# A change to a kernel

A Trainium2 kernel in raw Bass. Each change is traced through the code before it is run; then its result is given, and at the end why.

## The inputs

From the reference program:

~~~python
D_MODEL = 1024
BATCH = 1
SEQ = 256
DEPTH = 1
D_MIX = D_MODEL
D_ATT = D_MIX // 2
ATT_HEAD_DIM = 64
ATT_HEADS = D_ATT // ATT_HEAD_DIM
D_MLSTM = D_MIX - D_ATT
MLSTM_HEADS = 4
MLSTM_HEAD_DIM = D_MLSTM // MLSTM_HEADS
IN_WIDTH = 3 * D_ATT + 4 * D_MLSTM + 2 * MLSTM_HEADS
MOBA_BLOCK = 256
MOBA_TOPK = 3
MOBA_Q_CHUNK = 32
ROPE_THETA = 10000.0
MLSTM_CHUNK = 128
CONV_WIDTH = 4
N_GROUPS = 4
EXPERTS_PER_GROUP = 8
N_EXPERTS = N_GROUPS * EXPERTS_PER_GROUP
TOP_K_EXPERTS = 2
D_EXPERT = 512
MOE_BLOCK_ROWS = 256
NORM_EPS = 1e-6
NEG_INF = -1e30
DEPTH_2 = 2
N_MEM = 256
EPS = 1e-6
SEQ_WIDTH = 2 * D_MODEL
XA_HEADS = 4
XA_HEAD_DIM = D_MODEL // XA_HEADS
XA_WIDTH = XA_HEADS * XA_HEAD_DIM
MIX_WIDTH = SEQ_WIDTH + XA_WIDTH
GLA_HEADS = 4
GLA_DK = (D_MODEL // 2) // GLA_HEADS
GLA_DV = SEQ_WIDTH // GLA_HEADS
GLA_RANK = 16
GLA_TAU = 16.0
GLA_CHUNK = 64
S5_GROUP = 16
S5_GROUPS = SEQ_WIDTH // S5_GROUP
S5_STATE = 64
S5_CHUNK = 128
S5_DT_MIN = 1e-3
S5_DT_MAX = 1e-1
def setup_inputs(seed=0):
    out = dict(first_inputs(seed))
    for name, value in second_inputs(seed + 1).items():
        if name != "x":
            out[name + "_2"] = value
    return out
def setup_inputs(seed=0):
    import zlib
    import numpy as np
    out = dict(_drawn_inputs(seed))
    spreads = {}
    factors = {'norm1_g': 5.428,
     'conv_b': 8.0,
     'attn_out_g': 7.101,
     'mlstm_out_g': 8.0,
     'norm2_g': 3.912,
     'b_rg': 8.0,
     'b_re': 7.808,
     'norm_w_2': 3.109,
     'mem_norm_w_2': 8.0,
     'gla_gate_bias_2': 2.916,
     'gla_out_norm_w_2': 6.811,
     's5_lam_re_2': 200.0,
     's5_b_glu_2': 64.0,
     'final_norm_w_2': 22.489,
     's5_lam_im_2': 25.304,
     's5_log_step_2': 27.68,
     's5_b_re_2': 35.664,
     's5_b_im_2': 35.544,
     's5_c_re_2': 35.08,
     's5_c_im_2': 35.136}
    for name, (base, spread) in spreads.items():
        noise = np.random.default_rng([zlib.crc32(name.encode()), seed]).standard_normal(out[name].shape)
        drawn = base * np.exp(spread * noise) if base else spread * noise
        out[name] = jnp.asarray(drawn.astype(out[name].dtype))
    for name, factor in factors.items():
        out[name] = (out[name] * factor).astype(out[name].dtype)
    return out
~~~

## The kernel

This version passes the check below. Parts that the changes do not touch are left out, as marked.

~~~python
from contextlib import ExitStack
import numpy as np
import concourse.bass as bass
from concourse import mybir
F32 = mybir.dt.float32
F32R = mybir.dt.float32r
BF16 = mybir.dt.bfloat16
I32 = mybir.dt.int32
U32 = mybir.dt.uint32
ALU = mybir.AluOpType
ACT = mybir.ActivationFunctionType
AX = mybir.AxisListType.X
P = 128
TOK = 256
TT = TOK // P
# ... lines 16 to 44 left out
CONSTS, N_CONST = layout(("ident", 128), ("iota64", 2 * SLOTS), ("chunk_tri", 128), ("chunk_suffix", 128),
# ... lines 46 to 62 left out
class Core:
    def __init__(self, nc, ctx, dram):
# ... lines 65 to 75 left out
        self.ps = ctx.enter_context(nc.psum_tensor("ps", [P, 8, 512], F32))
# ... lines 77 to 80 left out
    def sb(self, name, shape, dt=F32, ctx=None):
        return (ctx or self.ctx).enter_context(self.nc.sbuf_tensor(name, shape, dt))
# ... lines 83 to 91 left out
    def c(self, name):
        if name in MIX_CONSTS:
            a, b = MIX_CONSTS[name]
            return self.mix_const[:, a:b]
        a, b = CONSTS[name]
        return self.const[:, a:b]
# ... lines 98 to 137 left out
def turn(k, pe, src, nf, dst, turned):
    for f in range(nf):
        for t in range(TT):
            last = pe.transpose(dst[:, f, t * P:(t + 1) * P], src[:, t, f * P:(f + 1) * P], k.c("ident"))
        last.then_inc(turned, 1)
# ... lines 143 to 183 left out
        return self.piece_done, sum(self.tile(q) is None for q, _o in self.pieces[:self.at[p] + 1])
# ... lines 185 to 188 left out
    w, bank = k.slot(n), banks.bank(p)
# ... lines 190 to 199 left out
def ada_tile(k, banks, pe, m, crep):
# ... lines 201 to 204 left out
    w, bank = k.slot(TILE_OF[p]), banks.bank(p)
    for i in range(2):
        for j in range(4):
            last = pe.matmul(bank[32 * j:32 * j + 32, :], crep[:, 2 * j + i, :], w[:, 2 * j + i, :],
                             start=(i == 0), stop=(i == 1), skip_group_check=True)
# ... lines 210 to 216 left out
        last = pe.matmul(banks.bank(p)[:, f:f + 1], part[:, f * P:(f + 1) * P], k.c("quarters")[:, 0:1],
                         start=True, stop=True)
# ... lines 219 to 224 left out
def stage_mix(k, a):
    nc, d = k.nc, k.dram
    with ExitStack() as ctx:
        sb = lambda n, s, dt=F32: k.sb(n, s, dt, ctx=ctx)
# ... lines 229 to 237 left out
        hs, hr, den = sb("head_ss", [P, TT, 12]), sb("head_rstd", [P, TT, 12]), sb("den", [P, TT, 4, 1])
# ... lines 239 to 278 left out
        qT = lambda h, t: qk_mT[:, h, 3 + t * P:3 + (t + 1) * P]
        kT = lambda h, t: qk_mT[:, 4 + h, 3 + t * P:3 + (t + 1) * P]
        with nc.Block() as block:
# ... lines 282 to 305 left out
            def _(pe):
# ... lines 307 to 320 left out
                for kk in range(KD):
                    for g in range(2):
                        last = pe.matmul(banks.bank("GT")[32 * g:32 * g + 4, 0:TOK], w_gate[:, kk, 4 * g:4 * g + 4],
                                         k.hT[:, kk, :], start=(kk == 0), stop=(kk == KD - 1), skip_group_check=True)
# ... lines 325 to 333 left out
                for t in range(TT):
                    last = pe.transpose(k.ps[:, 4, t * P:(t + 1) * P], q4[:, t * P:(t + 1) * P], k.c("ident"))
# ... lines 336 to 352 left out
                def turn_p(hp):
# ... lines 354 to 356 left out
                    for h in range(2):
                        for kt in range(2):
                            for t in range(TT):
                                last = pe.transpose(tps[:, h, kt, t * P:(t + 1) * P],
                                                    scores[:, hp % 2, h, t, kt * P:(kt + 1) * P], k.c("ident"))
# ... lines 362 to 402 left out
                for h in range(4):
                    for t in range(TT):
                        last = pe.matmul(sps[:, h, t * P:(t + 1) * P], kT(h, t), qT(h, t), start=True, stop=True)
                last.then_inc(s_raw, 1)
                pe.wait_ge(ops_out, 1)
                for h in range(4):
                    last = pe.transpose(k.ps[:, 4, h * P:(h + 1) * P], kT(h, 0), k.c("ident"))
# ... lines 410 to 426 left out
                for h in range(4):
                    last = pe.matmul(quarter(4, h), qT(h, 1), cst[:, h, :], start=True, stop=True)
                last.then_inc(inter_done, 1)
                ada_tile(k, banks, pe, 8, crep)
                def turn_mix(i):
                    pe.wait_ge(mix_ready, i + 1)
                    for f in range(4):
                        for t in range(TT):
                            last = pe.transpose(fm(4, 2)[:, f, t * P:(t + 1) * P],
                                                mix[:, t, (4 * i + f) * P:(4 * i + f + 1) * P], k.c("ident"))
                    last.then_inc(mix_turned, 1)
                def out_half(i):
                    pe.wait_ge(mixT_ready, i + 1)
                    for n in range(N_OUT):
                        k.wait_tile(pe, TILE_OF[f"O{n}"])
                        w = k.slot(TILE_OF[f"O{n}"])
                        for t in range(TT):
                            for kk in range(4 * i, 4 * i + 4):
                                last = pe.matmul(k.ps[:, 2 * n + t, :], mixT[:, kk, t * P:(t + 1) * P], w[:, kk, :],
                                                 start=(kk == 0), stop=(kk == KD - 1), skip_group_check=True)
# ... lines 447 to 541 left out
            def _(pool):
# ... lines 543 to 547 left out
                for i, (heads, width) in enumerate(((slice(0, 8), 64), (slice(8, 12), 128))):
                    pool.wait_ge(squares, i + 1)
                    pool.tensor_scalar(hr[:, :, heads], hs[:, :, heads], 1.0 / width, EPS, ALU.mult, ALU.add)
# ... lines 551 to 556 left out
            def _(dve):
# ... lines 558 to 694 left out
                def head_norm(i, c, width, heads, gain):
                    dve.tensor_tensor(sq[:, :, c:c + 512], mix[:, :, c:c + 512], mix[:, :, c:c + 512], ALU.mult)
                    dve.drain()
                    for t in range(TT):
                        last = dve.tensor_reduce(hs[:, t, heads], sq[:, t, c:c + 512].rearrange("p (h e) -> p h e", e=width),
# ... lines 700 to 798 left out
def stage_route(k, a):
    with ExitStack() as ctx:
        sb = lambda name, s, dt=F32: k.sb(name, s, dt, ctx=ctx)
# ... lines 802 to 817 left out
        (router_in, norm_f_in, summed, rstd_ready, scaled, turned, h_ready, logits, gap_ready, exp_done, chosen_ready, ranked,
         h_turned, part_ready, rest_ready) = (k.sem(n) for n in names)
        with k.nc.Block() as block:
# ... lines 821 to 841 left out
            def _(pe):
# ... lines 843 to 851 left out
                turn(k, pe, xn, KD, tps, turned)
# ... lines 853 to 862 left out
                for t in range(TT):
                    for f in range(KD):
                        last = pe.transpose(k.ps[:, 2 * t + f // 4, (f % 4) * P:(f % 4 + 1) * P],
                                            k.hT[:, f, t * P:(t + 1) * P], k.c("ident"))
# ... lines 867 to 909 left out
            def _(dve):
# ... lines 911 to 917 left out
                dve.wait_ge(turned, KD)
# ... lines 919 to 999 left out
def stage_experts(k, a):
    S2, HALF = 2 * SLOTS, TILE // 2
    with ExitStack() as ctx:
        sb = lambda name, s, dt=F32: k.sb(name, s, dt, ctx=ctx)
# ... lines 1004 to 1022 left out
        with k.nc.Block() as block:
# ... lines 1024 to 1045 left out
            def _(pe):
# ... lines 1047 to 1054 left out
                def turn_selection(b):
                    for t in range(TT):
                        last = pe.transpose(selT_ps[:, t * P:(t + 1) * P], selw[:, b, t, :], k.c("ident"))
                    last.then_inc(selT_done, 1)
                def scatter(b, t, start=False, stop=False):
                    for n, rows in ((0, lower), (1, upper)):
                        last = pe.matmul(acc[:, t, n, :], selT[rows, b, t * P:(t + 1) * P], y[rows, :],
                                         start=start, stop=stop, skip_group_check=True)
                    return last
                pe.sem_inc(done, DONE0)
# ... lines 1065 to 1069 left out
                pe.sem_inc(selT_done, 1)
                with pe.Fori(0, n_pass) as p:
                    with pe.Fori(0, N_EXP // 2) as i:
                        for b in range(2):
# ... lines 1074 to 1094 left out
                            pe.sem_inc(turn_begun, 1)
                            for f in range(4):
                                last = pe.transpose(actT_ps[:, f, :], act_s[:, f * P:(f + 1) * P],
                                                    k.c("ident")[0:SLOTS, 0:SLOTS])
# ... lines 1099 to 1130 left out
            def _(dve):
# ... lines 1132 to 1142 left out
                dve.sem_inc(zeroed, 1)
                dve.sem_inc(y_ready, 1)
                dve.sem_inc(act_ready, 1)
# ... lines 1146 to 1164 left out
def stage_first_end(k, a):
    with ExitStack() as ctx:
# ... lines 1167 to 1169 left out
        x_ready, summed, rstd_ready, x_normed, scaled, turned = (
            k.sem(s) for s in ("moe_added", "end_summed", "end_rstd_ready", "x_normed", "end_scaled", "end_turned"))
        tps = k.ps[:, 0:4, :].rearrange("p b (f t) -> p (b f) t", f=2)
        with k.nc.Block() as block:
            @block.vector
            def _(dve):
# ... lines 1176 to 1188 left out
                for f in range(KD):
                    dve.wait_ge(turned, 2 * (f // 2) + 2)
# ... lines 1191 to 1203 left out
            def _(pe):
                pe.wait_ge(scaled, TT)
                turn(k, pe, xn, KD, tps, turned)
def first_block(k, a):
    with ExitStack() as ctx:
        rows = k.hold_rows(("b_g1", "b_g2"), ctx)
        a |= {
            "logits": k.sb("logits", [P, TT, 36], ctx=ctx),
            "comb": k.sb("comb", [P, TT, N_EXP + 1], ctx=ctx),
            "rank": k.sb("rank", [P, TT, N_EXP + 1], ctx=ctx),
            "passes": k.sb("passes", [P, 1], I32, ctx=ctx),
            "crep": k.sb("crep", [P, KD, 32], ctx=ctx), "part": k.sb("ada_part", [P, 512], ctx=ctx),
            "expert_landed": [[[k.sem(f"expert_landed_{b}_{j}_{h}") for h in range(2)] for j in range(RING)] for b in range(2)],
            "gate_rows_in": rows,
        }
        with ExitStack() as mixing:
            k.mix_const = k.sb("mix_const", [P, N_MIX_CONST], ctx=mixing)
            stage_mix(k, a)
        a["ring2"] = k.sb("ring2", [P, RING, TILE], ctx=ctx)
        a["h2"] = k.sb("h2", [P, TT, 3, D], BF16, ctx=ctx)
        a["norm_f"] = k.sb("norm_f", [P, D], ctx=ctx)
        stage_route(k, a)
        a["moe"] = k.hT[:].rearrange("p f n -> p (f n)").rearrange("p (t d) -> p t d", t=TT)
        stage_experts(k, a)
        stage_first_end(k, a)
OUT_ORDER = {"gla": ((0, 0), (0, 1), (1, 0), (0, 2), (1, 1), (1, 2)), "s5": ((0, 2), (0, 0), (0, 1), (1, 2), (1, 0), (1, 1))}
class OutProjection:
    def __init__(self, k, name, first, zT, base, ctx, sq=None):
        self.k, self.first, self.zT, self.base, self.order = k, first, zT, base, OUT_ORDER[name]
        self.half_done = k.sem(f"{name}_out_half_done")
        self.added = k.sem(f"{name}_out_added")
        self.summed = k.sem(f"{name}_out_squared")
        self.sq = k.sb(f"{name}_out_sq", [P, 512], ctx=ctx) if sq is None else sq
        self.ss = k.sb(f"{name}_out_ss", [P, TT, 2], ctx=ctx)
        self.rstd = k.sb(f"{name}_out_rstd", [P, TT], ctx=ctx)
        self.rstd_ready = k.sem(f"{name}_out_rstd_ready")
    def bank(self, n, t):
        return self.k.ps[:, self.base + 2 * n + t, :]
    def ends(self, i):
        n = self.order[i][0]
        return all(m != n for m, _kb in self.order[i + 1:])
    def pe_tile(self, pe, i):
        k, (n, kb) = self.k, self.order[i]
        first = all(m != n for m, _kb in self.order[:i])
        k.wait_tile(pe, self.first + i)
        w = k.slot(self.first + i)
        for t in range(TT):
            for kk in range(KD):
                last = pe.matmul(self.bank(n, t), self.zT[:, 8 * kb + kk, t * P:(t + 1) * P], w[:, kk, :],
                                 start=(first and kk == 0), stop=(self.ends(i) and kk == KD - 1), skip_group_check=True)
            if self.ends(i) and t == 0:
                last.then_inc(self.half_done, 1)
        last.then_inc(k.tile_done, 1)
    def dve_add(self, dve, n):
        k = self.k
        for t in range(TT):
            if t == 0:
                dve.wait_ge(self.half_done, n + 1)
            else:
                dve.wait_ge(k.tile_done, self.first + max(i for i in range(6) if self.order[i][0] == n) + 1)
            x = k.x[:, t, n * 512:(n + 1) * 512]
            dve.tensor_tensor(x, x, self.bank(n, t), ALU.add).then_inc(self.added, 1)
    def act_squares(self, act, n):
        for t in range(TT):
            act.wait_ge(self.added, 2 * n + t + 1)
            act.activation(self.sq[:], self.k.x[:, t, n * 512:(n + 1) * 512], ACT.Square,
                           accum_out=self.ss[:, t, n:n + 1]).then_inc(self.summed, 1)
            act.drain()
    def pool_rstd(self, pool):
        pool.wait_ge(self.summed, 4)
        pool.tensor_tensor(out=self.rstd[:], in0=self.ss[:, :, 0], in1=self.ss[:, :, 1], op=ALU.add)
        pool.drain()
        rsqrt_mean(self.k, pool, self.rstd[:], self.rstd[:], D).then_inc(self.rstd_ready, 1)
def stage_gla_layer(k, a):
    with ExitStack() as ctx:
        sb = lambda n, s: k.sb(n, s, ctx=ctx)
        w_rank, w_up, rT = sb("w_rank", [P, KD, 16]), sb("w_up", [16, 512]), sb("rT", [16, TOK])
        rows = k.hold_rows(("gla_bias", "gla_out_g"), ctx)
        xqT, kmT, vm = sb("gla_xqT", [P, 8, TOK]), a["kmT"], a["vm"]
        qk, v, qT, kT = sb("gla_qk", [P, TT, 1024]), sb("gla_v", [P, TT, 2048]), sb("qT", [P, 4, TOK]), sb("kT", [P, 4, TOK])
# ... lines 1284 to 1289 stand in the diff
        p = v[:, 0, :].rearrange("p (i m) -> p i m", i=8)
        pT = v[:, 1, :].rearrange("p (h m t) -> p h m t", h=4, m=2)
        lr, li, ls, th, red, redc, t1, t2, ar, ai = (sb(f"s5_{x}", [P, 64]) for x in (
            "lam_re", "lam_im", "log_step", "th", "red", "redc", "t1", "t2", "ar", "ai"))
        ab, ab_T = sb("s5_ab", [P, 2, 64]), sb("s5_ab_rows_sb", [P, P])
        xn, zT = qk, a["zT"]
        out = OutProjection(k, "gla", T_GLA_OUT, zT, 0, ctx, sq=junk)
        names = ("low_rank_in", "gla_half_done", "half_out_dve", "half_out_act", "r_done", "rT_ready", "g_pre", "g_abs_ready",
                 "g_log_ready", "g_ready", "cum_done", "decay_exp_done", "decayed", "gla_turned", "gla_qkT_ready", "att_done",
                 "att_ready", "state_update_done", "state_ready", "o_tile_out", "o_ready", "o_copied", "o_summed",
                 "o_rstd_ready", "o_normed", "o_turned", "gla_z_ready", "xa0_scored", "xa0_max_ready", "xa0_exp_done",
                 "xa0_p_ready", "xa0_turned", "xa0_pT_ready", "xa0_out_done")
        (low_in, half_done, out_dve, out_act, r_done, rT_ready, g_pre, abs_ready, log_ready, g_ready, cum_done, exp_done,
         dec_ready, turned, qkT_ready, att_done, att_ready, upd_done, state_ready, tile_out, o_ready, o_copied, summed,
         rstd_ready, o_normed, o_turned, z_ready, scored, max_ready, xa_exp_done, p_ready, p_turned, pT_ready,
         xa_out) = (k.sem(n) for n in names)
        lam_in, dt_ready, args_ready, trig_ready, ab_ready, ab_turned, ab_copied, ab_out, s5_scaled, s5_turned = (
            k.sem(x) for x in ("lam_in", "dt_ready", "s5_args_ready", "s5_trig_ready", "s5_ab_ready", "s5_ab_turned",
                               "s5_ab_copied", "s5_ab_out", "s5_norm_scaled", "s5_norm_turned"))
        two = lambda b: k.ps[:, b:b + 2, :]
        fm = lambda x: x.rearrange("p b (f t) -> p (b f) t", f=2)
        lo, hi = k.ps[:, 0:4, :], k.ps[:, 4:8, :]
        s_ps = hi.rearrange("p h (t m) -> p (h t) m", t=2)
        t_ps = hi.rearrange("p h (m t) -> p h m t", m=2)
        kinds = ["tm"] * 6 + ["fm"] * 8
        dsts = [qk[:, :, m * 512:(m + 1) * 512] for m in range(2)] + [v[:, :, m * 512:(m + 1) * 512] for m in range(4)]
        dsts += [zT[:, 4 * m:4 * m + 4, :] for m in range(6)] + [xqT[:, 4 * m:4 * m + 4, :] for m in range(2)]
        DVE_HALVES, Z_HALVES, HALVES = 4, range(12, 24), 28
        def half_bank(i):
            bank = k.ps[:, 6 + i % 2, :]
            return bank if kinds[i // 2] == "tm" else bank.rearrange("p (f t) -> p f t", f=2)
        def half_dst(i):
            d, h = dsts[i // 2], i % 2
            return d[:, h, :] if kinds[i // 2] == "tm" else d[:, 2 * h:2 * h + 2, :]
# ... lines 1324 to 1329 stand in the diff
                sp.dma_start(w_rank[:], k.dram["w_rank"]).then_inc(low_in, 16)
                sp.dma_start(w_up[:], k.dram["w_up"]).then_inc(low_in, 16)
                sp.dma_start(*rows).then_inc(low_in, 16)
                for dst, name in ((lr, "lam_re_s"), (li, "lam_im_s"), (ls, "log_step_s")):
                    sp.dma_start(dst[:], k.dram[name]).then_inc(lam_in, 16)
                stream(k, sp, T_GLA, T_S5)
                sp.wait_ge(ab_out, 16)
            @block.tensor
            def _(pe):
                def half(i):
                    m, h = T_GLA + i // 2, i % 2
                    if h == 0:
                        k.wait_tile(pe, m)
                    if i >= 2:
                        pe.wait_ge(out_dve if i - 2 < DVE_HALVES else out_act,
                                   i - 1 if i - 2 < DVE_HALVES else i - 1 - DVE_HALVES)
                    w, bank = k.slot(m), half_bank(i)
                    if kinds[i // 2] == "tm":
                        for kk in range(KD):
                            last = pe.matmul(bank, k.hT[:, kk, h * P:(h + 1) * P], w[:, kk, :],
                                             start=(kk == 0), stop=(kk == KD - 1))
                    else:
                        for f in range(2):
                            for kk in range(KD):
                                last = pe.matmul(bank[:, f, :], w[:, kk, (2 * h + f) * P:(2 * h + f + 1) * P],
                                                 k.hT[:, kk, :], start=(kk == 0), stop=(kk == KD - 1))
# ... lines 1356 to 1376 stand in the diff
                    last = pe.matmul(k.ps[0:16, 2, 0:TOK], w_rank[:, kk, :], k.hT[:, kk, :],
                                     start=(kk == 0), stop=(kk == KD - 1))
                last.then_inc(r_done, 1)
                half(1)
                pe.wait_ge(rT_ready, 1)
                for t in range(TT):
                    last = pe.matmul(k.ps[:, t, :], rT[:, t * P:(t + 1) * P], w_up[:], start=True, stop=True)
                last.then_inc(g_pre, 1)
                half(2)
                half(3)
                half(4)
                pe.wait_ge(g_ready, 1)
                for t in range(TT):
                    pe.matmul(k.ps[:, 2 + t, :], k.c("chunk_tri"), g[:, t, :], start=True, stop=True)
                    pe.matmul(k.ps[:, 4 + t, :], k.c("chunk_suffix"), g[:, t, :], start=True, stop=True)
                    for h in range(4):
                        i = 2 * (4 * t + h)
                        last = pe.matmul(k.ps[:, 0, i:i + 2], g[:, t, h * P:(h + 1) * P], k.c("chunk_ind"),
                                         start=True, stop=True)
                last.then_inc(cum_done, 1)
                half(5)
                half(6)
                half(7)
# ... lines 1400 to 1405 stand in the diff
                    for t in range(TT):
# ... lines 1407 to 1430 stand in the diff
                    pe.wait_ge(o_normed, 1)
                    if r:
                        pe.wait_ge(z_ready, 1)
                    turn(k, pe, v[:, :, r * 1024:(r + 1) * 1024], KD, fm(lo), o_turned)
                    half(22 + r)
                for i in range(24, HALVES):
                    half(i)
                pe.wait_ge(out_act, HALVES - DVE_HALVES)
                for h in range(4):
                    for t in range(TT):
                        for c in range(2):
                            last = pe.matmul(s_ps[:, 2 * h + t, :], xqT[:, 2 * h + c, t * P:(t + 1) * P],
                                             kmT[:, 2 * h + c, :], start=(c == 0), stop=(c == 1))
                last.then_inc(scored, 1)
                pe.wait_ge(z_ready, 2)
                out.pe_tile(pe, 0)
                pe.wait_ge(p_ready, 1)
                for h in range(4):
                    for m in range(2):
                        for t in range(TT):
                            last = pe.transpose(t_ps[:, h, m, t * P:(t + 1) * P], p[:, 2 * h + t, m * P:(m + 1) * P],
                                                k.c("ident"))
                last.then_inc(p_turned, 1)
                out.pe_tile(pe, 1)
                pe.wait_ge(pT_ready, 1)
                for f in range(8):
                    for m in range(2):
                        last = pe.matmul(fm(hi)[:, f, :], vm[:, m, f * P:(f + 1) * P], pT[:, f // 2, m, :],
                                         start=(m == 0), stop=(m == 1))
                last.then_inc(xa_out, 1)
                out.pe_tile(pe, 2)
                pe.wait_ge(z_ready, 3)
                out.pe_tile(pe, 3)
                pe.wait_ge(ab_ready, 1)
                pe.transpose(k.ps[:, 4, 0:P], ab[:].rearrange("p c n -> p (c n)"), k.c("ident")).then_inc(ab_turned, 1)
                out.pe_tile(pe, 4)
                out.pe_tile(pe, 5)
                pe.wait_ge(ab_copied, 1)
                pe.wait_ge(s5_scaled, TT)
                turn(k, pe, xn, KD, fm(hi), s5_turned)
            @block.scalar
            def _(act):
                def take(i):
                    wait_half(act, i)
                    act.activation(half_dst(i), half_bank(i), ACT.Silu if i in Z_HALVES else ACT.Copy).then_inc(out_act, 1)
                act.wait_ge(abs_ready, 1)
                act.activation(lg, lg, ACT.Exp, scale=-1.0)
                act.drain()
                act.activation(lg, lg, ACT.Ln, bias=1.0).then_inc(log_ready, 1)
                take(4)
                act.wait_ge(cum_done, 1)
                act.activation(eq[:], two(2), ACT.Exp)
                act.activation(ek[:], two(2), ACT.Exp, scale=-1.0)
                act.activation(lg, two(4), ACT.Exp)
                act.activation(decay[:], k.ps[:, 0, 0:16], ACT.Exp).then_inc(exp_done, 1)
                for i in range(5, 16):
                    take(i)
                act.wait_ge(o_copied, 1)
                for t in range(TT):
                    for h in range(4):
                        i = 4 * t + h
                        act.activation(junk[:], v[:, t, h * 512:(h + 1) * 512], ACT.Square,
                                       accum_out=ss[:, i:i + 1]).then_inc(summed, 1)
                        act.drain()
                for i in range(16, HALVES):
                    take(i)
                act.wait_ge(max_ready, 1)
                for i in range(8):
                    last = act.activation(p[:, i, :], s_ps[:, i, :], ACT.Exp, bias=mx[:, i:i + 1], scale=1.0 / 16.0,
                                          accum_out=rs[:, i:i + 1])
                last.then_inc(xa_exp_done, 1)
                act.wait_ge(lam_in, 48)
                act.activation(ls[:], ls[:], ACT.Exp).then_inc(dt_ready, 1)
                act.wait_ge(args_ready, 1)
                act.activation(a["decay"][:], a["decay"][:], ACT.Exp)
                act.activation(ai[:], red[:], ACT.Sin)
                act.activation(ar[:], redc[:], ACT.Sin).then_inc(trig_ready, 1)
                act.wait_ge(ab_turned, 1)
                act.activation(ab_T[:], k.ps[:, 4, 0:P], ACT.Copy).then_inc(ab_copied, 1)
                act.wait_ge(ab_copied, 1)
                act.dma_start(k.dram["s5_ab_rows"].rearrange("c n p -> (c n) p"), ab_T[:]).then_inc(ab_out, 16)
                for n in range(2):
                    out.act_squares(act, n)
            @block.gpsimd
            def _(pool):
                pool.wait_ge(summed, 8)
                rsqrt_mean(k, pool, rstd[:], ss[:], 512).then_inc(rstd_ready, 1)
                out.pool_rstd(pool)
            @block.vector
            def _(dve):
                def take(i):
                    wait_half(dve, i)
                    dve.tensor_copy(half_dst(i), half_bank(i)).then_inc(out_dve, 1)
                dve.memset(a["half_pi"][:], float(np.pi / 2))
                take(0)
                dve.wait_ge(r_done, 1)
                dve.tensor_copy(rT[:], k.ps[0:16, 2, 0:TOK]).then_inc(rT_ready, 1)
                take(1)
                dve.wait_ge(g_pre, 1)
                dve.tensor_tensor(g, two(0), bc(k.row("gla_bias"), 1, TT), ALU.add)
                dve.drain()
                dve.scalar_tensor_tensor(out=lg, in0=g, scalar=-1.0, in1=g, op0=ALU.mult, op1=ALU.max).then_inc(abs_ready, 1)
                take(2)
                dve.wait_ge(log_ready, 1)
                dve.scalar_tensor_tensor(out=g, in0=g, scalar=0.0, in1=lg, op0=ALU.min, op1=ALU.subtract)
                dve.drain()
                dve.tensor_scalar(g, g, 1.0 / 16.0, None, ALU.mult).then_inc(g_ready, 1)
                take(3)
                dve.drain()
                dve.wait_ge(exp_done, 1)
                dve.scalar_tensor_tensor(out=q, in0=q, scalar=128 ** -0.5, in1=eq[:], op0=ALU.mult, op1=ALU.mult)
                dve.tensor_tensor(ek[:], key, ek[:], ALU.mult)
# ... lines 1543 to 1571 stand in the diff
                for t in range(TT):
                    for h in range(4):
                        o = v[:, t, h * 512:(h + 1) * 512]
                        i = 4 * t + h
                        last = dve.scalar_tensor_tensor(out=o, in0=o, scalar=rstd[:, i:i + 1], in1=k.row("gla_out_g"),
                                                        op0=ALU.mult, op1=ALU.mult)
                last.then_inc(o_normed, 1)
                for r in range(2):
                    dve.wait_ge(o_turned, KD * (r + 1))
                    dve.wait_ge(out_act, 16 + 4 * r - DVE_HALVES)
                    z = zT[:, 8 * r:8 * r + 8, :]
                    dve.tensor_tensor(z, z, fm(lo), ALU.mult).then_inc(z_ready, 1)
                dve.wait_ge(scored, 1)
                dve.tensor_reduce(mx[:], s_ps[:], AX, ALU.max)
                dve.drain()
                dve.tensor_scalar(mx[:], mx[:], -1.0 / 16.0, None, ALU.mult).then_inc(max_ready, 1)
                dve.wait_ge(xa_exp_done, 1)
                dve.reciprocal(rs[:], rs[:])
                dve.drain()
                for i in range(8):
                    last = dve.tensor_scalar(p[:, i, :], p[:, i, :], rs[:, i:i + 1], None, ALU.mult)
                last.then_inc(p_ready, 1)
                dve.wait_ge(p_turned, 1)
                dve.tensor_copy(pT, t_ps).then_inc(pT_ready, 1)
                dve.wait_ge(xa_out, 1)
                z = zT[:, 16:24, :]
                dve.tensor_tensor(z, z, fm(hi), ALU.mult).then_inc(z_ready, 1)
                dve.wait_ge(dt_ready, 1)
                dve.tensor_tensor(a["decay"][:], lr[:], ls[:], ALU.mult)
                dve.tensor_tensor(th[:], li[:], ls[:], ALU.mult)
                dve.drain()
                range_reduce(dve, red[:], t1[:], th[:])
                dve.drain()
                dve.tensor_scalar(a["turns"][:], red[:], 1.0 / TWO_PI, None, ALU.mult)
                quarter_turn(dve, redc[:], t1[:], red[:]).then_inc(args_ready, 1)
                dve.wait_ge(trig_ready, 1)
                dve.tensor_tensor(ab[:, 0, :], ar[:], a["decay"][:], ALU.mult)
                dve.tensor_tensor(ab[:, 1, :], ai[:], a["decay"][:], ALU.mult)
                dve.tensor_tensor(t1[:], lr[:], lr[:], ALU.mult)
                dve.tensor_tensor(t2[:], li[:], li[:], ALU.mult)
                dve.drain()
                dve.sem_inc(ab_ready, 1)
                dve.tensor_tensor(a["decay"][:], a["decay"][:], a["decay"][:], ALU.mult)
                dve.tensor_scalar(ar[:], ab[:, 0, :], -1.0, None, ALU.add)
                dve.tensor_tensor(t1[:], t1[:], t2[:], ALU.add)
                dve.drain()
                dve.reciprocal(t1[:], t1[:])
                dve.tensor_tensor(th[:], ar[:], lr[:], ALU.mult)
                dve.tensor_tensor(red[:], ab[:, 1, :], li[:], ALU.mult)
                dve.tensor_tensor(redc[:], ab[:, 1, :], lr[:], ALU.mult)
                dve.tensor_tensor(t2[:], ar[:], li[:], ALU.mult)
                dve.drain()
                dve.tensor_tensor(th[:], th[:], red[:], ALU.add)
                dve.tensor_tensor(redc[:], redc[:], t2[:], ALU.subtract)
                dve.drain()
                pairs = lambda x: x.rearrange("p (q j) -> p q j", j=4)
                coef_re, coef_im = a["coef"][:, 0], a["coef"][:, 1]
                dve.tensor_tensor(coef_re[:, :, 0, :], pairs(th[:]), pairs(t1[:]), ALU.mult)
                dve.tensor_tensor(coef_im[:, :, 0, :], pairs(redc[:]), pairs(t1[:]), ALU.mult)
                dve.drain()
                dve.tensor_tensor(pairs(th[:]), coef_re[:, :, 0, :], pairs(ab[:, 0, :]), ALU.mult)
                dve.tensor_tensor(pairs(t2[:]), coef_im[:, :, 0, :], pairs(ab[:, 1, :]), ALU.mult)
                dve.tensor_tensor(pairs(red[:]), coef_re[:, :, 0, :], pairs(ab[:, 1, :]), ALU.mult)
                dve.tensor_tensor(pairs(redc[:]), coef_im[:, :, 0, :], pairs(ab[:, 0, :]), ALU.mult)
                dve.drain()
                dve.tensor_tensor(coef_re[:, :, 1, :], pairs(th[:]), pairs(t2[:]), ALU.subtract)
                dve.tensor_tensor(coef_im[:, :, 1, :], pairs(red[:]), pairs(redc[:]), ALU.add)
                dve.drain()
                dve.tensor_scalar(a["coef"][:, 2:4], a["coef"][:, 0:2], -1.0, None, ALU.mult)
                for n in range(2):
                    out.dve_add(dve, n)
                dve.drain()
                dve.wait_ge(out.rstd_ready, 1)
                for t in range(TT):
                    dve.tensor_scalar(xn[:, t, :], k.x[:, t, :], out.rstd[:, t:t + 1], None, ALU.mult).then_inc(s5_scaled, 1)
                gain = k.col("norm_w_2", 8, KD)
                for f in range(KD):
                    dve.wait_ge(s5_turned, 2 * (f // 2) + 2)
                    dve.tensor_scalar(k.hT[:, f, :], fm(hi)[:, f, :], gain[:, f:f + 1], None, ALU.mult)
def stage_s5_scan(k, a):
    with ExitStack() as ctx:
        sb = lambda name, s: k.sb(name, s, ctx=ctx)
        S = TOK // 2
# ... lines 1655 to 1678 left out
        with k.nc.Block() as block:
# ... lines 1680 to 1730 left out
            def _(pe):
                def half(i):
                    m, h = T_S5 + i // 2, i % 2
                    if h == 0:
                        k.wait_tile(pe, m)
                    if i >= 2:
                        pe.wait_ge(half_out, i - 1)
                    w, out = k.slot(m), half_bank(i)
                    for kk in range(KD):
                        if i >= 28:
                            last = pe.matmul(out, k.memT[:, kk, h * P:(h + 1) * P], w[:, kk, :],
                                             start=(kk == 0), stop=(kk == KD - 1))
                    if i < 28:
                        rhs = k.hT if i < 24 else k.memT
                        for f in range(2):
                            for kk in range(KD):
                                last = pe.matmul(out[:, f, :], w[:, kk, (2 * h + f) * P:(2 * h + f + 1) * P],
                                                 rhs[:, kk, :], start=(kk == 0), stop=(kk == KD - 1))
                    last.then_inc(k.tile_done if h else half_done, 1)
                def bu(q):
# ... lines 1751 to 1755 left out
                    for c in range(2):
                        for e, w in enumerate((ab, b_fm[:, q % 2])):
                            for j in range(4):
                                rows = slice(32 * j, 32 * j + 32)
                                last = pe.matmul(k.ps[:, j, c * S:(c + 1) * S], w[rows, c, :], u_of(q)[rows, e, :],
                                                 start=(e == 0), stop=(e == 1), skip_group_check=True)
                    last.then_inc(bu_done, 1)
                def skip_product(q):
# ... lines 1764 to 1767 left out
                    for c in range(2):
                        last = pe.matmul(k.ps[:, 4 + q % 2, 2 * S:3 * S], b_sm[:, q % 2, c, :],
                                         cb[:, q % 2, c, 0].rearrange("p j g -> p (j g)"), start=(c == 0), stop=(c == 1),
                                         skip_group_check=True)
                    last.then_inc(skip_done, 1)
                def y(q):
# ... lines 1774 to 1776 left out
                    pe.matmul(out[:, 0:S], skip[:], u_of(q)[:, 0, :], start=True, stop=False, skip_group_check=True)
                    for c, x in enumerate((x_re, x_im)):
                        for e in range(2):
                            for j in range(4):
                                last = pe.matmul(out[32 * j:32 * j + 32, e * S:(e + 1) * S], cb[:, q % 2, c, 1 - e, j, :],
                                                 x[:, j, e:e + S], start=False, stop=(c == 1), skip_group_check=True)
# ... lines 1783 to 1833 left out
            def _(dve):
# ... lines 1835 to 1861 left out
                for q in range(N):
# ... lines 1863 to 1877 left out
                    for j in range(4):
                        d = a["decay"][:, 4 * q + j:4 * q + j + 1].broadcast_to([P, S])
# ... lines 1880 to 1889 left out
                    dve.sem_inc(table_used, 1)
# ... lines 1891 to 1896 left out
def stage_s5_out(k, a, out_dram):
    with ExitStack() as ctx:
        sb = lambda name, s: k.sb(name, s, ctx=ctx)
# ... lines 1900 to 1904 left out
        (scored, max_ready, exp_done, p_ready, turned, pT_ready, out_done, y_gelu, z_silu, sig_ready, z_ready,
# ... lines 1906 to 1913 left out
        with k.nc.Block() as block:
# ... lines 1915 to 1924 left out
            def _(pe):
                def glu(n):
# ... lines 1927 to 1929 left out
                    for r in range(2):
# ... lines 1931 to 1935 left out
                        for f in range(4):
                            for kk in range(KD):
                                last = pe.matmul(o[:, f, :], w[:, kk, f * P:(f + 1) * P], uT[:, 8 * r + kk, :],
                                                 start=(r == 0 and kk == 0 and f % 2 == 0), stop=(r == 1 and kk == KD - 1),
                                                 skip_group_check=True)
# ... lines 1941 to 1949 left out
                for h in range(4):
                    for m in range(2):
                        for t in range(TT):
                            last = pe.transpose(t_ps[:, h, m, t * P:(t + 1) * P], p[:, 2 * h + t, m * P:(m + 1) * P],
                                                k.c("ident"))
                last.then_inc(turned, 1)
# ... lines 1956 to 1994 left out
            def _(dve):
# ... lines 1996 to 2008 left out
                dve.wait_ge(turned, 1)
                dve.tensor_copy(pT[:], t_ps[:]).then_inc(pT_ready, 1)
                dve.drain()
                def gate(n):
# ... lines 2013 to 2016 left out
                    dve.sem_inc(sig_used, 1)
# ... lines 2018 to 2035 left out
def tail(k, mem, out):
    with ExitStack() as ctx:
        a = {"zT": k.sb("zT", [P, 24, TOK], ctx=ctx), **mem}
        for n in ("decay", "turns"):
# ... lines 2040 to 2054 left out
def constants():
# ... lines 2056 to 2061 left out
    put("ident", np.eye(P))
# ... lines 2063 to 2082 left out
def s5_arrays(g):
    lam_re, lam_im, step = g["s5_lam_re_2"][0], g["s5_lam_im_2"][0], g["s5_log_step_2"][0]
    def state(v):
# ... lines 2086 to 2096 left out
    return {
        "lam_re_s": state(lam_re), "lam_im_s": state(lam_im),
        "log_step_s": state(np.broadcast_to(step[:, None], (P, 64))),
# ... lines 2100 to 2170 left out
~~~

## The check

Each version is built for the chip and then run in the instruction-level simulator with its race detector on. The run must end, and the outputs must be finite and agree with the reference within bounds. A version can fail by a data race, a semaphore race, a deadlock, NaN or inf, wrong values, a read of memory that it has not written, or a refusal by the build. The simulator fills memory that was never written with NaN and refuses most reads of bytes that still belong to an earlier tile.

## Change 1, to the kernel above

~~~diff
--- before.py
+++ after.py
@@ -1284,6 +1284,7 @@
         state, eq, ek = sb("gate_state", [P, 4, 512]), sb("exp_q", [P, TT, 512]), sb("exp_k", [P, TT, 512])
         g, lg = state[:, 0:2, :], state[:, 2:4, :]
         att = eq[:].rearrange("p t n -> p (t n)").rearrange("p (i n) -> p i n", i=8)
+        endT = sb("k_end_turned", [P, 4, TT, 64])
         decay, ss, rstd, junk = sb("decay", [P, 16]), sb("o_ss", [P, 8]), sb("o_rstd", [P, 8]), sb("o_sq", [P, 512])
         q, key = qk[:, :, 0:512], qk[:, :, 512:1024]
         mx, rs = sb("xa0_mx", [P, 8]), sb("xa0_rs", [P, 8])
@@ -1324,6 +1325,9 @@
         def wait_half(engine, i):
             engine.wait_ge(k.tile_done if i % 2 else half_done, T_GLA + i // 2 + 1 if i % 2 else i // 2 + 1)
         rows_of = lambda c: slice(64 * c, 64 * c + 64)
+        state_ps = lambda h: two((4, 0, 2, 4)[h])
+        endT_ps = k.ps[:, 4, :].rearrange("p (h t s) -> p h t s", h=4, t=TT)
+        cross_ps = k.ps[0:64, 0, :].rearrange("p (i s) -> p i s", i=8)
         with k.nc.Block() as block:
             @block.sync
             def _(sp):
@@ -1356,21 +1360,21 @@
                     last.then_inc(k.tile_done if h else half_done, 1)
                 def intra(t):
                     for h in range(4):
-                        pe.matmul(lo[:, h, :], att[:, 2 * h + t, :], v[:, t, h * 512:(h + 1) * 512],
-                                  start=True, stop=False, skip_group_check=True)
-                def inter(t, c, stop):
+                        last = pe.matmul(lo[:, h, :], att[:, 2 * h + t, :], v[:, t, h * 512:(h + 1) * 512],
+                                         start=True, stop=(t == 0), skip_group_check=True)
+                    return last
+                def inter(t):
                     for h in range(4):
-                        pe.wait_ge(state_ready, 4 * (2 * t + c - 1) + h + 1)
-                        last = pe.matmul(lo[rows_of(c), h, :], qT[:, h, t * P + 64 * c:t * P + 64 * c + 64],
-                                         state[:, h, :], start=False, stop=stop, skip_group_check=True)
+                        last = pe.matmul(lo[:, h, :], qT[:, h, t * P:(t + 1) * P], state[:, h, :],
+                                         start=False, stop=True, skip_group_check=True)
                     return last
-                def update(t, c, hs):
-                    for h in hs:
-                        i = 4 * (2 * t + c) + h
-                        if i >= 2:
-                            pe.wait_ge(state_ready, i - 1)
-                        pe.matmul(k.ps[:, 4 + h % 2, :], key[rows_of(c), t, h * P:(h + 1) * P],
-                                  v[rows_of(c), t, h * 512:(h + 1) * 512], start=True, stop=True).then_inc(upd_done, 1)
+                def update(t, h):
+                    if h == 3:
+                        pe.wait_ge(state_ready, 1)
+                    for c in range(2):
+                        last = pe.matmul(state_ps(h)[:, c, :], key[rows_of(c), t, h * P:(h + 1) * P],
+                                         v[rows_of(c), t, h * 512:(h + 1) * 512], start=True, stop=True)
+                    last.then_inc(upd_done, 1)
                 half(0)
                 pe.wait_ge(low_in, 48)
                 for kk in range(KD):
@@ -1400,6 +1404,10 @@
                 pe.wait_ge(dec_ready, 1)
                 turn(k, pe, q, 4, fm(two(0)), turned)
                 turn(k, pe, ek, 4, fm(two(2)), turned)
+                for h in range(4):
+                    for t in range(TT):
+                        last = pe.transpose(endT_ps[:, h, t, :], key[0:64, t, h * P:(h + 1) * P], k.c("ident")[0:64, 0:64])
+                last.then_inc(turned, 1)
                 half(8)
                 pe.wait_ge(qkT_ready, 1)
                 for h in range(4):
@@ -1407,24 +1415,25 @@
                         s = slice(t * P, (t + 1) * P)
                         last = pe.matmul(k.ps[:, 4 + h // 2, 256 * (h % 2) + t * P:256 * (h % 2) + (t + 1) * P],
                                          kT[:, h, s], qT[:, h, s], start=True, stop=True)
+                for h in range(4):
+                    for t in range(TT):
+                        last = pe.matmul(cross_ps[:, 2 * h + t, :], endT[:, h, t, :], qT[:, h, t * P + 64:(t + 1) * P],
+                                         start=True, stop=True)
                 last.then_inc(att_done, 1)
                 for i in range(9, 12):
                     half(i)
                 pe.wait_ge(att_ready, 1)
                 pe.wait_ge(out_act, 12 - DVE_HALVES)
-                intra(0)
-                update(0, 0, range(4))
+                for h in range(4):
+                    update(0, h)
                 half(12)
-                inter(0, 1, True)
-                update(0, 1, range(4))
-                pe.sem_inc(o_ready, 1)
+                pe.wait_ge(state_ready, 4)
+                intra(0).then_inc(o_ready, 1)
                 half(13)
                 pe.wait_ge(tile_out, 1)
                 intra(1)
-                inter(1, 0, False)
-                update(1, 0, range(4))
+                inter(1).then_inc(o_ready, 1)
                 half(14)
-                inter(1, 1, True).then_inc(o_ready, 1)
                 for i in range(15, 22):
                     half(i)
                 for r in range(2):
@@ -1543,29 +1552,28 @@
                 dve.drain()
                 dve.tensor_tensor(key, key, lg, ALU.mult).then_inc(dec_ready, 1)
                 dve.memset(att, 0.0)
-                dve.wait_ge(turned, 8)
+                dve.wait_ge(turned, 9)
                 dve.tensor_copy(qT[:], fm(two(0)))
+                dve.tensor_copy(endT[:], endT_ps)
                 dve.tensor_copy(kT[:], fm(two(2))).then_inc(qkT_ready, 1)
                 dve.drain()
                 dve.wait_ge(att_done, 1)
                 dve.copy_predicated(att, bc(k.c("chunk_tri"), 1, 8).bitcast(U32),
-                                    k.ps[:, 4:6, :].rearrange("p b (i t) -> p (b i) t", i=4)).then_inc(att_ready, 1)
-                for t, c in ((0, 0), (0, 1), (1, 0)):
-                    for h in range(4):
-                        i = 2 * t + c
-                        ups = k.ps[:, 4 + h % 2, :]
-                        dve.wait_ge(upd_done, 4 * i + h + 1)
-                        if i == 0:
-                            ins = dve.tensor_copy(state[:, h, :], ups)
-                        else:
-                            j = 2 * (4 * t + h) + c
-                            ins = dve.scalar_tensor_tensor(out=state[:, h, :], in0=state[:, h, :], scalar=decay[:, j:j + 1],
-                                                           in1=ups, op0=ALU.mult, op1=ALU.add)
-                        ins.then_inc(state_ready, 1)
+                                    k.ps[:, 4:6, :].rearrange("p b (i t) -> p (b i) t", i=4))
+                for h in range(4):
+                    dve.tensor_scalar(qT[:, h, 192:256], qT[:, h, 192:256], decay[:, 2 * (4 + h):2 * (4 + h) + 1], None, ALU.mult)
+                dve.drain()
+                dve.tensor_copy(att[0:64, :, 64:128], cross_ps).then_inc(att_ready, 1)
+                for h in range(5):
+                    if h < 4:
+                        dve.wait_ge(upd_done, h + 1)
+                        dve.tensor_scalar(state[:, h, :], state_ps(h)[:, 0, :], decay[:, 2 * h + 1:2 * h + 2], None, ALU.mult)
+                    if h:
+                        dve.tensor_tensor(state[:, h - 1, :], state[:, h - 1, :], state_ps(h - 1)[:, 1, :], ALU.add
+                                          ).then_inc(state_ready, 1)
                     dve.drain()
-                    if (t, c) == (0, 1):
-                        dve.wait_ge(o_ready, 1)
-                        dve.tensor_copy(v[:, 0, :].rearrange("p (h e) -> p h e", h=4), lo).then_inc(tile_out, 1)
+                dve.wait_ge(o_ready, 1)
+                dve.tensor_copy(v[:, 0, :].rearrange("p (h e) -> p h e", h=4), lo).then_inc(tile_out, 1)
                 dve.wait_ge(o_ready, 2)
                 dve.tensor_copy(v[:, 1, :].rearrange("p (h e) -> p h e", h=4), lo).then_inc(o_copied, 1)
                 dve.wait_ge(rstd_ready, 1)
~~~

### Trace

1. The hunks, in order.
 - Hunk 1: new SBUF tensor `endT`, [P, 4, TT, 64], fp32, 2048 bytes per partition.
 - Hunk 2: views `state_ps` (bank pairs 4-5, 0-1, 2-3, 4-5), `endT_ps` (bank 4), `cross_ps` (bank 0, partitions 0-63).
 - Hunk 3: `intra` returns its last matmul and stops for t=0; `inter` takes 128 queries; `update` writes two banks per head and has one wait, on `state_ready`.
 - Hunk 4: eight transposes of `key[0:64, t, ...]` into bank 4 and a ninth `turned` increment.
 - Hunk 5: eight cross matmuls before `att_done`; the PE sequence over banks 0-5, `state_ready` and `o_ready` is rewritten.
 - Hunk 6: DVE waits for 9, copies `endT`, scales `qT[:, h, 192:256]`, fills `att[0:64, :, 64:128]`, and builds `state` in a five-trip loop.

2. Hunk 1: does it fit? The growth is 2 KiB and the ring and constant sizes are left out, so no total can be formed. Some risk of refusal stays open, a small one.

3. Hunk 4, operands. `pe.transpose(endT_ps[:, h, t, :], key[0:64, t, h*P:(h+1)*P], ident[0:64, 0:64])`: the input is 64 partitions by 128 columns, the output 128 by 64, and the identity sits on the input's partitions. The view has 4·2·64 = 512 columns, exactly one bank. Output and input are both fp32. Legal.

4. Is `key` final, and is bank 4 free? PE waits for `dec_ready`, carried by `dve.tensor_tensor(key, key, lg, ALU.mult)`. Bank 4 held the suffix sums; ACT read them in `act.activation(lg, two(4), ACT.Exp)` before `exp_done`, which DVE awaited before `dec_ready`. Halves use only banks 6 and 7. Both are ordered.

5. Count on `turned`. `turn` increments once per f: 4 for q, 4 for ek, then 1, giving 9. The DVE wait is 9, so `endT_ps` is complete before its copy. The copies of qT, endT and kT run in DVE order and the last one carries `qkT_ready`; the Trainium skill's PSUM page calls the VectorE queue strict FIFO, and the increment belongs to the last of the three.

6. Attention and cross matmuls. After `qkT_ready`, PE overwrites bank 4 (`endT_ps`, already copied) and bank 5, then bank 0 (`fm(two(0))`, already copied). Cross: lhsT `endT[:, h, t, :]` is [128, 64], rhs `qT[:, h, t*P+64:(t+1)*P]` is [128, 64], output [64, 64] at `2*h + t`. Each is a complete start/stop group, so a cleared written-bit hurts no open sum. `att_done` now sits on the last cross matmul, h=3, t=1. The `last` of the first loop no longer carries the increment; the last cross matmul, issued after it, does, and matmuls complete in program order.

7. Is the cross term right? `key` carries decay from row s to the end of its 64-row chunk; `q` carries the decay from the start of chunk 1 and the 128^-0.5 scale. Their product is the decay from s to the query across the boundary. The previous form applied the same product through `state` after chunk 0. The `att` index 2h+t agrees with the PSUM address: h=3, t=1 lies in bank 5, column 384, i=7. The destination is keys 0-63 against queries 64-127. `dve.memset(att, 0.0)` covers the whole tile beforehand, and the drain between predicated copy and cross copy fixes their order even if the two overlapped.

8. Could scaling `qT[:, h, 192:256]` in place hit a reader? The attention and cross matmuls need the unscaled values, and DVE waits for `att_done` first. The later reader is `inter(1)`, behind `att_ready`, which follows the drain. The index `2*(4+h)` equals 2·(4t+h)+c at t=1, c=0: the decay of tile 1's first chunk, which is what a query in its second chunk needs on the entering state. Correct.

9. `update`, by hand. PE passes `att_ready` and `out_act` ≥ 8; ACT takes halves 4 to 11 are then done, so all of v has landed (halves 0-3 are qk, by DVE).
 - h=0: banks 4, 5. Their attention scores were read by `copy_predicated`, ahead of `att_ready`.
 - h=1: banks 0, 1. Bank 0's cross scores were read by the instruction carrying `att_ready`.
 - h=2: banks 2, 3, free since `qkT_ready`.
 - h=3: banks 4, 5 again, after `state_ready` ≥ 1.
 Rows 0-63 and 64-127 are different row tiles. The PSUM page warns against two row tiles in one bank at once; `state_ps(h)[:, c, :]` gives c=0 and c=1 different banks, and bank reuse at h=3 is held by the semaphore.

10. DVE loop against it.
 - h=0: wait 1, scale bank 4 into state[0], drain.
 - h=1: wait 2, scale bank 0 into state[1]; add bank 5 to state[0], count 1, drain.
 - h=2: wait 3; add bank 1 to state[1], count 2.
 - h=3: wait 4, which PE can reach after count 1; add bank 3, count 3.
 - h=4: add bank 5 to state[3], count 4.
 PE's fourth update needs only count 1, given before DVE asks for `upd_done` 4. No cycle. Every read-after-write on `state` has a drain between. At count 1, both bank 4 and bank 5 have been read, the former before a drain.

11. Does the formula hold? `decay[:, 2*h+1]` is t=0, c=1, so state = d·U0 + U1, the state after tile 0. Later states are not used by 256 tokens. Each add has one PSUM input and one SBUF input, and all operands start at partition 0, so no Vector operand rule is touched. `state` overlays `g` and `lg`; PE's reads of g ended before `cum_done`, and DVE's read of lg precedes `dec_ready`.

12. Outputs. PE waits for `state_ready` 4, then `intra(0)` overwrites banks 0-3, all of whose update products have been consumed. Tile 0 needs no entering state, and `stop=(t == 0)` ends those groups. `o_ready` 1 now rides on the last matmul, so DVE's overwrite of `v[:, 0, :]` follows every PE read of it. `tile_out` then holds `intra(1)`: per bank a start, closed by `inter(1)` with start=False, both full [128, 512]. `o_ready` 2 gates the second copy. The removed waits inside `inter` are covered by the earlier wait for 4, and that loop makes exactly 4 increments.

13. Halves 12-14 still wait on earlier ACT takes in banks 6 and 7, and ACT waits on nothing newly moved. `o_copied`, `summed` and `o_normed` keep their counts; the turns into `lo` follow the copy of tile 1.

14. Weighing: no fault was met. The riskiest access is the reuse of banks 4-5 by `update(0, 3)`, closed by `pe.wait_ge(state_ready, 1)`. The next is the in-place scaling of qT, closed by `dve.wait_ge(att_done, 1)`. What remains open is the unseen SBUF total. The forecast is a pass.

Verdict before the run: it passes the check (chance of passing: 90 in 100).

### Result

The version passed the check. It also gave the right result on a Trainium2 chip.

## Why change 1 passed

A near version failed with a data race:

~~~text
PsumBankConflict: PSUM bank conflict (core 0): DVE READ(ps) and the earlier PE WRITE(ps) both use PSUM bank 0, partitions 0-31, and nothing orders them: the earlier instruction is PE instruction #3522 and engine DVE is only synchronized with PE instructions through #3505.
Prior Instruction I-2548 :  PE Matmult wait:S[state_ready]>=4 out=[dt.float32@ps_set:[[4096, 128], [1, 512]]] in=[dt.float32@gla_v_set:[[4096, 128], [1, 512]], dt.float32@exp_q_set:[[1024, 128], [1, 128]]] start_tensor_calc=True stop_tensor_calc=False tile_size=(128, 128) tile_position=(0, 0) 
[cut]
~~~

From that version to this one:

~~~diff
--- before.py
+++ after.py
@@ -1361,6 +1361,7 @@
                 def intra(t):
                     for h in range(4):
-                        pe.matmul(lo[:, h, :], att[:, 2 * h + t, :], v[:, t, h * 512:(h + 1) * 512],
-                                  start=True, stop=False, skip_group_check=True)
+                        last = pe.matmul(lo[:, h, :], att[:, 2 * h + t, :], v[:, t, h * 512:(h + 1) * 512],
+                                         start=True, stop=(t == 0), skip_group_check=True)
+                    return last
                 def inter(t):
                     for h in range(4):
@@ -1428,6 +1429,5 @@
                 half(12)
                 pe.wait_ge(state_ready, 4)
-                intra(0)
-                pe.sem_inc(o_ready, 1)
+                intra(0).then_inc(o_ready, 1)
                 half(13)
                 pe.wait_ge(tile_out, 1)
~~~

The weakest place is the hand-over of tile 0's output to DVE. `intra(0)` writes banks 0-3 as its last work, and DVE then runs `dve.wait_ge(o_ready, 1)` and copies `lo` into `v[:, 0, :]`. `intra(0).then_inc(o_ready, 1)` keeps it right: `last` is the matmul of head 3. The PSUM page gives the rule: an increment on an engine instruction fires at completion, matmuls complete in program order, and the sequencer waits only for dispatch.

The near version had `intra(0)` followed by `pe.sem_inc(o_ready, 1)`. Its message names a PE matmul with `S[state_ready]>=4`, input `exp_q_set` (the memory of `att`) and bank 0, which is head 0 of `intra(0)`. The DVE READ is not printed in full; likely it is the copy of `lo`. DVE was ordered only through #3505, before #3522.

The earlier passing kernel also used `pe.sem_inc(o_ready, 1)`. There DVE had first waited for `upd_done` up to 8, carried by matmuls of `update(0, 1, range(4))` issued after `inter(0, 1, True)`, so those completions covered the output. The new order puts all updates before `intra(0)`, so `upd_done` 4 covers nothing of it. The reuse of banks 4-5 is held separately by `pe.wait_ge(state_ready, 1)`.

The trace in hindsight. The forecast was right. Step 12 decided it: it saw that `o_ready` 1 "now rides on the last matmul" and therefore orders the DVE copy after PE. The last step ranked the reuse of banks 4-5 and the qT scaling as riskiest and left out the `o_ready` hand-over, the place where the near version broke. It also did not say that the old `upd_done` waits up to 8, removed here, had covered the bare `sem_inc`. Step 2 rested on left-out sizes; the successful build settles that the added 2048 bytes per partition fit.

To carry over. When accumulating matmuls are moved behind the updates whose semaphore used to cover them, check that the increment releasing their PSUM reader sits on the last of those matmuls, on a later matmul or on a drain, and not on a separate `sem_inc` with no drain or covering wait between, which by the PSUM page is no completion signal.
